# A change to a kernel

A Trainium2 kernel in Tile. Each change is traced through the code before it is run; then its result is given, and at the end why.

## The inputs

From the reference program:

~~~python
D_MODEL = 1024
BATCH = 1
SEQ = 2048
DEPTH = 1
DEC_BATCH = 1
DEC_SEQ = 2048
PAST_LEN = 128
HEAD_DIM = 64
N_HEADS = 8
N_KV_HEADS = 2
Q_PER_KV = N_HEADS // N_KV_HEADS
ATTN_WIDTH = N_HEADS * HEAD_DIM
KV_WIDTH = N_KV_HEADS * HEAD_DIM
N_FGROUPS = 8
FGROUP_DIM = 64
F_WIDTH = N_FGROUPS * FGROUP_DIM
MIX_WIDTH = ATTN_WIDTH + F_WIDTH
IN_WIDTH = ATTN_WIDTH + 2 * KV_WIDTH + ATTN_WIDTH + F_WIDTH + F_WIDTH
PLE_DIM = 256
GRID_W = 64
Q_BLOCK = 128
ROPE_THETA = 10000.0
EPS = 1e-6
kernel_name = "hybrid_gqa_fnet_encoder"
_drawn_inputs = setup_inputs
def setup_inputs(seed: int = 0) -> dict:
    key = jax.random.key(seed)
    ks = jax.random.split(key, 16)
    f32 = jnp.float32
    nrm = lambda k, shape, s: jax.random.normal(k, shape, f32) * s
    return {
        "x_prompt": nrm(ks[0], (BATCH, SEQ, D_MODEL), 1.0),
        "x_sample": nrm(ks[1], (DEC_BATCH, DEC_SEQ, D_MODEL), 1.0),
        "p_prompt": nrm(ks[2], (DEPTH, BATCH, SEQ, PLE_DIM), 1.0),
        "p_sample": nrm(ks[3], (DEPTH, DEC_BATCH, DEC_SEQ, PLE_DIM), 1.0),
        "g_norm": 1.0 + nrm(ks[4], (DEPTH, D_MODEL), 0.02),
        "w_in": nrm(ks[5], (DEPTH, D_MODEL, IN_WIDTH), D_MODEL ** -0.5),
        "g_q": 1.0 + nrm(ks[6], (DEPTH, HEAD_DIM), 0.02),
        "g_k": 1.0 + nrm(ks[7], (DEPTH, HEAD_DIM), 0.02),
        "w_fmix": nrm(ks[8], (DEPTH, N_FGROUPS, FGROUP_DIM, FGROUP_DIM), FGROUP_DIM ** -0.5),
        "w_out": nrm(ks[9], (DEPTH, MIX_WIDTH, D_MODEL), MIX_WIDTH ** -0.5),
        "g_ple": 1.0 + nrm(ks[10], (DEPTH, D_MODEL), 0.02),
        "w_ple_gate": nrm(ks[11], (DEPTH, D_MODEL, D_MODEL), D_MODEL ** -0.5),
        "w_ple": nrm(ks[12], (DEPTH, PLE_DIM, D_MODEL), PLE_DIM ** -0.5),
        "g_final": 1.0 + nrm(ks[13], (D_MODEL,), 0.02),
    }
def setup_inputs(seed=0):
    import zlib
    import numpy as np
    out = dict(_drawn_inputs(seed))
    spreads = {}
    factors = {'g_norm': 7.738,
     'g_q': 8.0,
     'g_k': 8.0,
     'g_ple': 64.0,
     'g_final': 7.503,
     'p_prompt': 2.987,
     'p_sample': 2.979,
     'w_ple_gate': 4.461,
     'w_ple': 2.982}
    for name, (base, spread) in spreads.items():
        noise = np.random.default_rng([zlib.crc32(name.encode()), seed]).standard_normal(out[name].shape)
        drawn = base * np.exp(spread * noise) if base else spread * noise
        out[name] = __import__('jax').numpy.asarray(drawn.astype(out[name].dtype))
    for name, factor in factors.items():
        out[name] = (out[name] * factor).astype(out[name].dtype)
    return out
~~~

## The kernel

This version passes the check below. Parts that the changes do not touch are left out, as marked.

~~~python
import math
from contextlib import ExitStack
import numpy as np
import concourse.bass as bass
import concourse.tile as tile
import concourse.bass_isa as bass_isa
from concourse import mybir
F32 = mybir.dt.float32
F16 = mybir.dt.float16
I32 = mybir.dt.int32
AF = mybir.ActivationFunctionType
ALU = mybir.AluOpType
AX = mybir.AxisListType
PSUM = bass.MemoryType.PSUM
SEQ = 2048
DM = 1024
NT = 16
HD = 64
EPS = 1e-6
U_SC = 2.0 ** 8
W_EXP = 14
QK_EXP = 9
V_SC = 2.0 ** -18
K_ONE = 2.0 ** 12
CAP = 5.0
FILL = 755.0
AHEAD = 13
PVG = 4
NBF = 5
NW = 16
AH = 2
FP = 2
RATE = 1.15
FIRST, SLOW = 30, 0.85
LAG = 3
P32 = 7
O4 = 6
MB = 2
PAD = 6
_E = mybir.EngineType
ALL = {_E.PE, _E.Activation, _E.DVE, _E.Pool, _E.SP}
SPLIT3 = ((0, 0), (0, 1), (1, 0))
def token_order():
    p = np.arange(64)
    order = np.zeros((NT, 128), int)
    order[0, :64] = 16 * p
    order[8, :64] = 16 * p + 8
    for t in (0, 8):
        order[t, 64:] = (SEQ - order[t, :64]) % SEQ
    order[0, 64] = SEQ // 2
    p = np.arange(128)
    for t in range(1, 8):
        order[t] = 16 * (p // 16 + 8 * (p % 16)) + t
        order[t + 8] = SEQ - order[t]
    return order
def shape_constants():
    f = np.float32
    order = token_order()
    inv = (f(10000.0) ** (-np.arange(16, dtype=f) / f(16))).astype(f)
    row = np.repeat(np.arange(32, dtype=f), 64)
    col = np.tile(np.arange(64, dtype=f), 32)
    ar, ac = row[:, None] * inv, col[:, None] * inv
# ... lines 63 to 69 left out
    for v, t in enumerate((0, 8, 1)):
        r = (order[t] - t) // 16
        for g, ms in enumerate(groups):
            for i, m in enumerate(ms):
# ... lines 74 to 76 left out
    def spectrum(g, tok):
# ... lines 78 to 80 left out
        mm = 128 - m if conj else m
        i, slot = (0, 1) if mm == 64 else (groups[g].index(mm), 0)
        for t in range(NT):
# ... lines 84 to 87 left out
            re[(2 * i + slot) * 16 + t], im[(2 * i + slot) * 16 + t] = w.real, w.imag
            if mm not in (0, 64):
# ... lines 90 to 100 left out
    c2x = np.zeros((128, 128))
    c2x[:, 0] = (a - b) / 2
    c = np.arange(64)
    a = 2 * np.pi * (np.outer(c, c) % 64) / 64
    sc = 1.0 / math.sqrt(2048 * 64)
    m12 = np.stack([np.cos(a), np.sin(a)], 1) * sc
    m12 = np.concatenate([m12, m12], -1)
    ident = np.eye(128)
    return dict(
        c_rope=np.ascontiguousarray(rope),
        c_dft1=c1.astype(f),
        c_dft2=c2.reshape(8, 128, 256).astype(f),
        c_dft2x=c2x.astype(f),
        c_m12=np.ascontiguousarray(m12.astype(f)),
        c_ident=ident.astype(f),
    )
class Build:
    def __init__(self, ctx, tc, a, y):
        self.ctx, self.tc, self.nc = ctx, tc, tc.nc
        self.a, self.y = a, y
        nc = self.nc
# ... lines 122 to 128 stand in the diff
        self.ahead = iter(())
        self.nw2k = 10
        self.sc = {}
        d = lambda n, s, t: nc.dram_tensor(n, s, t, kind="Internal").ap()
        self.qTd = [d(f"qTd{s}", (NT, 128, 8, 128), F16) for s in range(2)]
        self.kTd = [d(f"kTd{s}", (2, 128, NT // 2, 3, 128), F16) for s in range(2)]
        self.vd = [d(f"vd{s}", (2, 128, NT, 64), F32) for s in range(2)]
        self.gd = [d(f"gd{s}", (128, NT, 512), F32) for s in range(2)]
        self.gfd = [d(f"gfd{s}", (NT, 128, 512), F32) for s in range(2)]
        self.fod = [d(f"fod{s}", (NT, 128, 512), F32) for s in range(2)]
        self.agd = [d(f"agd{s}", (2, 512, SEQ), F32) for s in range(2)]
        self.bdd = d("bdd", (128, 2, 4, 128), F32)
# ... lines 141 to 149 stand in the diff
            return [-1]
        tk = [None]
        def go():
            fn()
            tk[0] = self.nflush
        (self.d1 if first else self.dq).append(go)
        return tk
    def defer_slow(self, fn):
        if self.dq is None:
            fn()
            return [-1]
        tk = [None]
        def go():
            fn()
            tk[0] = self.nflush - 1
        self.slow.append(go)
        return tk
    def run_slow(self, n):
        for _ in range(min(n, len(self.slow))):
            self.slow.pop(0)()
    def flush1(self):
# ... lines 171 to 173 left out
    def flush(self):
        self.flush1()
        q, self.dq = self.dq, []
        for fn in q:
            fn()
        self.nflush += 1
    def after(self, ticket, more=0):
        while self.dq is not None and (ticket[0] is None or self.nflush <= ticket[0] + more):
            yield None
    def keep(self, name, shape, dt=F32):
        return self.const.tile(shape, dt, name=name, tag=name)
    def rsqrt(self, x, n, u="", e=None, st=None):
        st = st or self.st
        e = e or self.nc.vector
        tl = lambda m: st.tile([128, n], F32, name=f"rs{u}{n}_{m}", tag=f"rs{u}{n}_{m}", bufs=2)
        y, hx = tl("y"), tl("hx")
        e.tensor_scalar(out=y[:].bitcast(I32), in0=x.bitcast(I32), scalar1=-0.5, scalar2=float(0x5F3759DF),
                        op0=ALU.mult, op1=ALU.add)
        e.tensor_scalar(out=hx[:], in0=x, scalar1=-0.5, scalar2=None, op0=ALU.mult)
        for it in range(3):
# ... lines 194 to 198 left out
            if e is self.nc.vector:
                e.scalar_tensor_tensor(out=w[:], in0=t[:], scalar=c, in1=y[:], op0=ALU.add, op1=ALU.mult)
            else:
                e.tensor_scalar(out=t[:], in0=t[:], scalar1=c, scalar2=None, op0=ALU.add)
                e.tensor_tensor(out=w[:], in0=t[:], in1=y[:], op=ALU.mult)
            if it == 2:
                e.tensor_tensor(out=z[:], in0=y[:], in1=w[:], op=ALU.add)
            y = z
        return y
    def pow2(self, name, m, exp):
        nc, st = self.nc, self.st
        mm = st.tile([128, 1], F32, name="p2_mm")
        nc.gpsimd.partition_all_reduce(mm[:], m, 128, bass_isa.ReduceOp.max)
        return self.pow2_all(name, mm, exp)
    def pow2_all(self, name, mm, exp):
        nc, st = self.nc, self.st
        p = st.tile([128, 1], F32, name="p2_p")
        nc.vector.tensor_scalar(out=p[:], in0=mm[:], scalar1=1e-30, scalar2=None, op0=ALU.max)
# ... lines 217 to 220 left out
        nc.vector.tensor_scalar(out=s[:].bitcast(I32), in0=p[:].bitcast(I32), scalar1=-1,
                                scalar2=(254 + exp) << 23, op0=ALU.mult, op1=ALU.add)
# ... lines 223 to 232 left out
    def weights(self, blocks, stage, ahead):
        nc, st = self.nc, self.st
        sl = {}
        def load(i):
            if i < 8 * len(blocks):
                _, src, cols, _, _ = blocks[i // 8]
                sl[i] = stage(i % 8, cols)
                nc.sync.dma_start(sl[i], src[i % 8 * 128:(i % 8 + 1) * 128, :])
# ... lines 241 to 243 left out
        for b, (name, src, cols, g, dest) in enumerate(blocks):
            mx = st.tile([128, 8], F32, name="w_mx")
            for k in range(8):
                nc.vector.tensor_reduce(out=mx[:, k:k + 1], in_=sl[8 * b + k], op=ALU.max, axis=AX.X,
                                        apply_absolute_value=True)
                yield 0.0
            if g is not None:
                m2 = st.tile([128, 8], F32, name="w_m2")
                nc.vector.tensor_tensor(out=m2[:], in0=mx[:], in1=g[:], op=ALU.mult)
                mx = m2
            m1 = st.tile([128, 1], F32, name="w_m1")
            nc.vector.tensor_reduce(out=m1[:], in_=mx[:], op=ALU.max, axis=AX.X, apply_absolute_value=True)
            mm = st.tile([128, 1], F32, name="p2_mm")
            nc.gpsimd.partition_all_reduce(mm[:], m1[:], 128, bass_isa.ReduceOp.max)
            yield 0.0
            s, i = self.pow2_all("w_" + name, mm, W_EXP)
            self.sc[name] = i
            if g is not None:
                gs = st.tile([128, 8], F32, name="w_gs")
# ... lines 263 to 265 left out
            for k in range(8):
                w = sl.pop(8 * b + k)
                f = gs[:, k:k + 1] if g is not None else s[:]
                nc.scalar.activation(dest[:, 0, k, :], w, AF.Copy, scale=f)
# ... lines 270 to 274 left out
    def weight_far(self, name, src, cols, g, pool):
        nc, st = self.nc, self.st
        sl, ahead, nk = {}, AH, src.shape[0] // 128
        def load(j):
            if j < 2 * nk:
                sl[j] = pool.tile([128, 512], F32, name="w_st", tag="w2k", bufs=self.nw2k)
                nc.sync.dma_start(sl[j][:, :cols], src[j % nk * 128:(j % nk + 1) * 128, :])
# ... lines 282 to 284 left out
        mx = st.tile([128, 8], F32, name="w_mx")
        for k in range(nk):
            load(k + ahead)
            self.defer(lambda w=sl.pop(k), k=k: nc.vector.tensor_reduce(
                out=mx[:, k:k + 1], in_=w[:, :cols], op=ALU.max, axis=AX.X, apply_absolute_value=True))
            yield
        f = [None] * nk
        def scale():
            m = mx
            if g is not None:
                m = st.tile([128, 8], F32, name="w_m2")
                nc.vector.tensor_tensor(out=m[:], in0=mx[:], in1=g[:], op=ALU.mult)
            m1 = st.tile([128, 1], F32, name="w_m1")
            nc.vector.tensor_reduce(out=m1[:], in_=m[:, :nk], op=ALU.max, axis=AX.X, apply_absolute_value=True)
            s, self.sc[name] = self.pow2("w_" + name, m1[:], W_EXP)
            f[:] = [s[:]] * nk
            if g is not None:
                gs = st.tile([128, 8], F32, name="w_gs")
                nc.vector.tensor_scalar(out=gs[:], in0=g[:], scalar1=s[:], scalar2=None, op0=ALU.mult)
                f[:] = [gs[:, k:k + 1] for k in range(nk)]
        self.defer(scale)
        self.wd[name] = nc.dram_tensor("wd_" + name, (128, 2, nk, cols), F16, kind="Internal").ap()
        for _ in range(3):
            yield
        for k in range(nk):
            load(k + nk + ahead)
            w = sl.pop(k + nk)
            o = pool.tile([128, 2, 512], F16, name="w_o", tag="w2k", bufs=self.nw2k)
            nc.scalar.activation(o[:, 0, :cols], w[:, :cols], AF.Copy, scale=f[k])
            def low(k=k, w=w, o=o):
# ... lines 315 to 317 left out
            self.defer(low)
            yield
    def embed_rows(self, pool):
        nc, st = self.nc, self.st
        src = [self.a[n].rearrange("a o (t r) d -> r (a o t) d", t=NT) for n in ("p_prompt", "p_sample")]
        self.ptd = nc.dram_tensor("ptd", (2 * NT, 128, 4, 128), F16, kind="Internal").ap()
        self.pb = self.keep("pb", [128, 2 * NT])
        tl = {}
        def load(i):
            if i < NT:
                tl[i] = pool.tile([128, 2, 256], F32, name="p_in", tag="w2k", bufs=self.nw2k)
                j = 2 * i % NT
                nc.sync.dma_start(tl[i][:], src[2 * i // NT][:, j:j + 2, :])
# ... lines 331 to 334 left out
        for i in range(NT):
            load(i + 2)
            x, b = tl.pop(i), self.pb[:, 2 * i:2 * i + 2]
            nc.vector.tensor_reduce(out=b, in_=x[:], op=ALU.max, axis=AX.X, apply_absolute_value=True)
# ... lines 339 to 341 left out
            f = st.tile([128, 2], F32, name="p_f")
            nc.vector.tensor_scalar(out=f[:].bitcast(I32), in0=b.bitcast(I32), scalar1=-1,
                                    scalar2=(254 + W_EXP) << 23, op0=ALU.mult, op1=ALU.add)
            yield
            hl = pool.tile([128, 2, 2, 256], F16, name="p_hl", tag="w2k", bufs=self.nw2k)
            for t in range(2):
                nc.scalar.activation(hl[:, t, 0, :], x[:, t, :], AF.Copy, scale=f[:, t:t + 1])
# ... lines 349 to 359 left out
    def mm(self, ps, lhs, rhs, n=512, ks=8):
        i = 0
        for k in range(ks):
            for ia, ib in SPLIT3:
                self.nc.tensor.matmul(ps, lhs(ia, k), rhs(ib, k), start=(i == 0), stop=(i == 3 * ks - 1))
                i += 1
            if k + 1 < ks:
                yield 3 * n / 2400
        yield 3 * n / 2400
# ... lines 369 to 389 left out
    def setup2(self, tmp):
        nc, a, st = self.nc, self.a, self.st
        self.gqk = []
        for n in ("g_q", "g_k"):
            gb = self.gb[n]
            m = st.tile([128, 1], F32, name="g_m")
            nc.vector.tensor_reduce(out=m[:], in_=gb[:], op=ALU.max, axis=AX.X, apply_absolute_value=True)
            s, i = self.pow2_all(n, m, QK_EXP)
            self.sc[n] = i
# ... lines 399 to 405 left out
            self.gqk.append(t)
    def channel_map(self, pool):
        nc, a = self.nc, self.a
        tl = lambda n, *s: pool.tile(list(s), F32, name=n, tag="w2k", bufs=self.nw2k)
        m12, wf, bd = tl("m12", 64, 2, 128), tl("wfm", 64, 8, 64), [tl("bd", 128, 4, 128) for _ in range(2)]
# ... lines 411 to 414 left out
        for _ in range(4):
            yield
        for v in range(2):
            ps = self.bank()
# ... lines 419 to 424 left out
    def scales(self):
        st = self.st
        for n in ("q", "kv"):
            self.inv(n)
        for n in ("q", "kv"):
            t = self.mul1("sq_" + n, self.sc["inv_" + n][:], self.sc["inv_" + n][:])
            self.sc["ms_" + n] = self.scaled("ms_" + n, t[:], 1.0 / HD)
        t = self.mul1("qk_i", self.sc["g_q"][:], self.sc["g_k"][:])
        self.sc["s_scale"] = self.scaled("s_scale", t[:], HD ** -0.5)
        self.sc["s_nscale"] = self.scaled("s_nscale", t[:], -(HD ** -0.5))
    def inv(self, n):
        self.sc["inv_" + n] = self.scaled("inv_" + n, self.sc[n][:], 1.0 / U_SC)
    def scale_f(self):
        self.inv("f")
    def scale_gf(self):
        self.inv("gf")
        self.sc["h_gf"] = self.scaled("h_gf", self.sc["inv_gf"][:], 0.5)
    def scale_ga(self):
        self.inv("ga")
        self.sc["h_ga"] = self.scaled("h_ga", self.sc["inv_ga"][:], 0.5)
    def scale_a(self):
        t = self.mul1("va_i", self.sc["inv_kv"][:], self.sc["h_ga"][:])
        self.sc["a_bound"] = t
        self.sc["a_scale"] = self.scaled("a_scale", t[:], 1.0 / V_SC)
    def scales3(self):
        for n in ("pg0", "pg1"):
            self.sc["h_" + n] = self.scaled("h_" + n, self.sc[n][:], 0.5 / U_SC)
        for n in ("wp0", "wp1"):
            h = self.scaled("h_" + n, self.sc[n][:], 0.5 * 2.0 ** -W_EXP)
            self.sc["p_" + n] = self.keep("p_" + n, [128, 2 * NT])
            self.nc.vector.tensor_scalar(out=self.sc["p_" + n][:], in0=self.pb[:], scalar1=h[:], scalar2=None,
                                         op0=ALU.mult)
    def xrow(self, s, t):
        v = self.a["x_prompt" if s == 0 else "x_sample"]
        return v.rearrange("o (t r) d -> t (o r) d", t=NT)[t]
    def project(self, P, PU, W, early, wkv, wq, wga, bg, mid):
        nc, st = self.nc, self.st
        CH, NC = 2, NT // 2
# ... lines 463 to 466 left out
        X, SU, R, HL, U, Z, QN, T1, QS, VL, RT, PQ, PK, KD, KS = ({} for _ in range(15))
        stores, stores_next = [], []
        ok = lambda j: j is not None and 0 <= j < n
# ... lines 470 to 492 left out
        def newton(iq, iu, sq):
            ms = P.tile([128, 11 * CH], F32, name="n_ms", bufs=2)
            q, u = ms[:, :10 * CH].rearrange("p (t h) -> p t h", t=CH), ms[:, 10 * CH:]
            if sq is not None:
                ss = P.tile([128, CH, 10], F32, name="q_ss", bufs=2)
# ... lines 498 to 535 left out
        def mm_q(i, tt):
            PQ[i, tt] = self.bank()
            uc = U[i]
            self.drain(self.mm(PQ[i, tt][:], lambda b, k: uc[:, tt, b, k, :], lambda b, k: W["q"][:, b, k, :]))
        def mm_kv(i, tt):
            PK[i, tt] = self.bank()
            uc = U[i]
            self.drain(self.mm(PK[i, tt][:, :256], lambda b, k: uc[:, tt, b, k, :], lambda b, k: W["kv"][:, b, k, :],
                               256))
        def mm_tile(i, tt):
# ... lines 546 to 558 left out
            def late():
                nc.vector.tensor_reduce(out=self.vmax[s][:, t:t + 1], in_=pkv[:, 128:256], op=ALU.max, axis=AX.X,
                                        apply_absolute_value=True)
                stores_next.append(lambda: nc.sync.dma_start(
                    self.vd[s][:, :, t, :].rearrange("v p d -> p v d"), vs[:, tt]))
# ... lines 564 to 595 left out
        def hi_q(i):
            t1 = T1[i]
            qs = P.tile([128, CH, 8, 2, 64], F16, name="qs", bufs=1)
            ks = P.tile([128, 2, 3, CH, 64], F16, name="ks", bufs=1)
# ... lines 600 to 603 left out
        def lo_q(i):
            s, c = steps[i]
            t1 = T1.pop(i)
            qs, ks = QS.pop(i)
# ... lines 608 to 637 left out
        def append(i):
            sweeps.append(self.sweep_chunk(*steps[i], U.pop(i), P, self.WF))
# ... lines 640 to 650 left out
        def iteration(i):
# ... lines 652 to 692 left out
            if i == n + 3:
                self.drain(bg)
                self.drain(self.ahead)
# ... lines 696 to 698 left out
        both = lambda f, i: [f(i, tt) for tt in range(CH)]
# ... lines 700 to 705 left out
        for _ in range(3):
# ... lines 707 to 713 left out
        for _ in range(4):
# ... lines 715 to 717 left out
        for _ in range(5):
# ... lines 719 to 726 left out
        for _ in range(4):
# ... lines 728 to 766 left out
    def sweep_f(self, s, c, uc, pool, W):
        nc = self.nc
        CH = 2
# ... lines 770 to 792 left out
    def sweep_ga(self, s, c, uc, pool, W):
        nc = self.nc
        CH = 2
# ... lines 796 to 814 left out
    def fourier2(self, pool, hook):
# ... lines 816 to 845 left out
        def mix(t, fT, fx):
# ... lines 847 to 859 left out
            def both():
                for y in range(2):
                    nc.vector.tensor_tensor(out=fo[y][:], in0=ps[:], in1=fo[1][:],
                                            op=ALU.subtract if y else ALU.add)
                    nc.gpsimd.tensor_tensor(out=fo[y][:], in0=fo[y][:], in1=GF.pop((t, y))[:], op=ALU.mult)
            def fin():
                for y in range(2):
                    c = 2 * (t % 8) + y
                    nc.vector.tensor_reduce(out=self.fmax[t // 8][:, c:c + 1], in_=fo[y][:], op=ALU.max,
                                            axis=AX.X, apply_absolute_value=True)
                    tiles(nc.sync.dma_start, t, y, self.fod, fo[y], False)
            self.defer(both, True)
            self.tick = self.defer(lambda: self.defer(lambda: self.defer(lambda: self.defer(fin))))
# ... lines 873 to 878 left out
        while todo:
            todo.pop(0)()
        for _ in range(3):
            yield None
        prev = iter(())
        for t in range(16):
            if t == 10:
                yield from self.after(half, 3)
                yield "half"
            loads(t + FP)
            g, c = [G.pop((t, i)) for i in range(2)], C.pop(t)
            fT = pool.tile([128, 4, 2, 128], F32, name="fT", bufs=2)
            fx = None
            for i in range(2):
                ps = self.bank()
# ... lines 894 to 896 left out
                nc.scalar.activation(fT[:, :, :, 64 * i:64 * i + 64], ps[:].rearrange("p (r y d) -> p r y d", r=4, y=2),
                                     AF.Copy, scale=self.sc["h_gf"][:])
# ... lines 899 to 901 left out
                u = next(prev, None)
                if u is not None:
                    yield u
            if t % 8 == 0:
# ... lines 906 to 908 left out
                ps = self.bank()
# ... lines 910 to 912 left out
                nc.scalar.activation(fx[:], ps[:].rearrange("p (r d) -> p r d", r=4), AF.Copy,
                                     scale=self.sc["h_gf"][:])
                yield 0.86
            prev = mix(t, fT, fx)
        yield from prev
        yield from self.after(self.tick, 3)
    def unit_order(self):
        units = []
        for s in range(2):
            a, b = [[(s, kv, t) for t in range(NT)] for kv in range(2)]
            head, tail = (a[:LAG], []) if s else ([], b[NT - LAG:])
            a, b = a[len(head):], b[:NT - len(tail)]
            mix = sorted([((i + 0.5) / len(a), 0, x) for i, x in enumerate(a)] +
                         [((i + 0.5) / len(b) + 1e-3, 1, x) for i, x in enumerate(b)])
            units += head + [x for _, _, x in mix] + tail
        return units
    def attention(self, kvp):
        nc, st = self.nc, self.st
        units = self.unit_order()
        n = len(units)
        last = {units[u][:2]: u for u in range(n)}
# ... lines 934 to 944 left out
        def load_q(u):
# ... lines 946 to 949 left out
            for b, q in enumerate((q1, q2)):
# ... lines 951 to 953 left out
        def scores(u, j):
# ... lines 955 to 957 left out
            todo = [] if j else [(kone, MR.pop(u))]
# ... lines 959 to 961 left out
            for i, (w, q) in enumerate(todo):
                for e in range(2):
                    sl = slice(64 * e, 64 * e + 64)
                    nc.tensor.matmul(S[u][e][:], w[sl], q[sl].rearrange("p h q -> p (h q)"), start=j == i == 0,
                                     stop=i + 1 == len(todo), skip_group_check=True)
            for e in range(2):
                nc.scalar.activation(p[:, e, :], S[u][e][:], AF.Exp, scale=self.sc["s_scale"][:])
            if j == 1:
                ACC[u] = pool.tile([128, 2, 512], F32, name="acc", bufs=2)
                nc.gpsimd.tensor_tensor(out=ACC[u][:], in0=P[u, 0][:], in1=p[:], op=ALU.add)
            elif j > 1:
                nc.gpsimd.tensor_tensor(out=ACC[u][:], in0=ACC[u][:], in1=p[:], op=ALU.add)
            if j == 7:
                nc.gpsimd.tensor_tensor(out=ACC[u][:, 0, :], in0=ACC[u][:, 0, :], in1=ACC[u][:, 1, :], op=ALU.add)
                del Q[u], S[u]
                if u == last[s, kv]:
                    for b in range(2):
                        del kt[s, kv, b]
        def maxima(u, k, first=False):
            s, kv, t = units[u]
            h, half = k // 2, k % 2
            if first:
                ps = [self.psX.tile([128, 512], F32, name="ps_x")[:] for _ in range(2)]
# ... lines 985 to 987 left out
            for c in range(2):
                sl = slice(64 * c, 64 * c + 64)
                nc.tensor.matmul(ps[c], Q[u][0][sl, h, :], kt[s, kv, half][sl, :, 0, :], start=True, stop=True)
            if k == 0:
                MX[u] = st.tile([128, 4, 2, 2 if first else 1], F32, name="a_mx", tag=f"a_mx{int(first)}", bufs=2)
# ... lines 993 to 996 left out
            for c, x in enumerate(ps if first else [pm[:]]):
                nc.vector.reduce_max(MX[u][:, h, half, c:c + 1], x, axis=AX.X)
            if k < 7:
                return
            mx = MX.pop(u)
            m = st.tile([128, 4], F32, name="a_m4", bufs=2)
            nc.vector.tensor_reduce(out=m[:], in_=mx[:].rearrange("p h a b -> p h (a b)"), op=ALU.max, axis=AX.X)
            M4[u] = m
        def negate(u):
            m = M4.pop(u)
            nc.scalar.activation(nm[:].rearrange("p (e c) -> p e c", e=2)[:, :, 0:4],
                                 m[:].unsqueeze(1).to_broadcast([128, 2, 4]), AF.Copy, scale=-1.0 / K_ONE)
        def max_rows(u):
            ps = self.bank()
# ... lines 1011 to 1014 left out
        def pv(u, j0):
# ... lines 1016 to 1019 left out
            for j in range(j0, j0 + PVG):
                p = P.pop((u, j))
# ... lines 1022 to 1025 left out
            if j0 + PVG == 8:
                if u == last[s, kv]:
# ... lines 1028 to 1030 left out
        def gather(u):
            o = O.pop(u)
            tb = pool.tile([128, 2, 128], F32, name="tb", bufs=1)
            at = pool.tile([128, 2, 128], F32, name="at", bufs=2)
            AT[u] = at
            ov = o[:].rearrange("p (c e q) -> p e c q", e=2, q=128)
            for e in range(2):
                nc.scalar.activation(tb[64 * e:64 * e + 64], ov[64 - 64 * e:128 - 64 * e, e], AF.Copy,
                                     scale=self.sc["a_scale"][64 - 64 * e:128 - 64 * e, :])
            def add():
                for e in range(2):
                    sl = slice(64 * e, 64 * e + 64)
                    nc.vector.scalar_tensor_tensor(out=at[sl], in0=ov[sl, e], scalar=self.sc["a_scale"][sl, :],
                                                   in1=tb[sl], op0=ALU.mult, op1=ALU.add)
            self.defer(lambda: self.defer(add))
        def sums(u):
            s, kv, t = units[u]
            acc, at = ACC.pop(u), AT.pop(u)
            av = acc[:, 0, :].rearrange("p (c e q) -> p e c q", e=2, q=128)
            ps = self.bank()
# ... lines 1051 to 1055 left out
            def store():
                nc.sync.dma_start(self.agd[s][0, kv * 256:(kv + 1) * 256, t * 128:(t + 1) * 128].rearrange(
                    "(c p) q -> p c q", p=128), at[:])
                self.passed.add((s, kv, t))
            self.defer(store)
# ... lines 1061 to 1068 left out
        nc.gpsimd.tensor_tensor(out=own[:], in0=self.ident[:, 0:4], in1=self.ident[:, 64:68], op=ALU.add)
# ... lines 1070 to 1088 left out
        fresh = {last[0, kv]: kv for kv in range(2)}
        for g in range(8 * n + 7):
# ... lines 1091 to 1099 left out
            self.drain(lead(g))
# ... lines 1101 to 1108 left out
    def mix_max(self, s):
        nc, st = self.nc, self.st
        m = st.tile([128, 4], F32, name="mx4")
        nc.vector.tensor_reduce(out=m[:, 0:1], in_=self.tmax[s][:], op=ALU.max, axis=AX.X)
        nc.vector.tensor_reduce(out=m[:, 1:2], in_=self.vmax[s][:], op=ALU.max, axis=AX.X)
        nc.vector.tensor_reduce(out=m[:, 2:3], in_=self.fmax[s][:], op=ALU.max, axis=AX.X)
        mm = st.tile([128, 4], F32, name="mx4r")
        nc.gpsimd.partition_all_reduce(mm[:, 0:3], m[:, 0:3], 128, bass_isa.ReduceOp.max)
        return mm
    def mix_scale(self, s, mm):
        nc, st = self.nc, self.st
        b = st.tile([128, 1], F32, name="mxb")
        nc.vector.tensor_scalar(out=b[:], in0=mm[:, 0:1], scalar1=mm[:, 1:2], scalar2=self.sc["a_bound"][:],
                                op0=ALU.mult, op1=ALU.mult)
        nc.vector.tensor_tensor(out=b[:], in0=b[:], in1=mm[:, 2:3], op=ALU.max)
        sc, inv = self.pow2_all(f"mix{s}", b, W_EXP)
        iv = [self.mul1(f"mixo{s}{n}", inv[:], self.sc[f"wo{n}"][:]) for n in range(2)]
        return sc, iv
    def mix(self, s, out):
        sc = []
        yield from self.after(self.defer(lambda: sc.append(self.mix_max(s))), 1)
        yield from self.after(self.defer(lambda: out.append(self.mix_scale(s, sc[0]))))
    def outp(self, pool0, ow, open_pool):
        nc, st = self.nc, self.st
        N2 = 2 * NT
        yv = [self.y[s].rearrange("o (t r) d -> t (o r) d", t=NT) for s in range(2)]
        X, M, PT, HT, IN, TK, TM = ({} for _ in range(7))
        ok = lambda t: 0 <= t < N2
        def load(t):
            ag = pool0.tile([128, 3, 4, 128], F32, name="ag", bufs=1)
            IN[t] = ag
            d = self.agd[t // NT].rearrange("a (k p) c -> a p k c", p=128)[:, :, :, t % NT * 128:(t % NT + 1) * 128]
            return [
                lambda: nc.sync.dma_start(ag[:, 0], d[0]),
                lambda: nc.sync.dma_start(ag[:, 2], d[1]),
                lambda: nc.sync.dma_start(ag[:, 1].rearrange("p k q -> p (k q)"), self.fod[t // NT][t % NT]),
                *[lambda: None] * PAD,
                lambda: TM.update({t: self.defer(lambda: nc.gpsimd.tensor_tensor(
                    out=ag[:, 0], in0=ag[:, 0], in1=ag[:, 2], op=ALU.mult))}),
            ]
        def load_x(t):
            X[t] = pool.tile([128, DM], F32, name="h", bufs=4)
            nc.sync.dma_start(X[t][:], self.xrow(t // NT, t % NT))
        def split(t):
            ag = IN.pop(t)[:, 0:2].rearrange("p a k q -> p (a k) q")
            msc = mix[t // NT][0]
            mh = pool0.tile([128, 2, 8, 128], F16, name="mh", bufs=MB)
            fT = pool0.tile([128, 2, 4, 128], F16, name="mT", bufs=MB)
            M[t] = mh, fT
            nc.scalar.activation(mh[:, 0], ag, AF.Copy, scale=msc[:])
            turn = lambda b: nc.sync.dma_start_transpose(fT[:, b], mh[:, b, 4:8, :].rearrange("p k q -> p (k q)"))
            turn(0)
            def low():
                nc.vector.scalar_tensor_tensor(out=mh[:, 1], in0=ag, scalar=msc[:], in1=mh[:, 0],
                                               op0=ALU.mult, op1=ALU.subtract)
                turn(1)
            return self.defer_slow(low)
        def load_p(t):
# ... lines 1167 to 1195 stand in the diff
            else:
                sq = pool.tile([128, DM], F16, name="sq", bufs=1)[:]
            nc.scalar.activation(sq, X[t][:], AF.Square, accum_out=ss[:, u:u + 1])
        def norm(ss):
            ms = st.tile([128, 2], F32, name="h_ms")
            e = nc.vector if self.dq is None else nc.gpsimd
            e.tensor_scalar(out=ms[:], in0=ss[:], scalar1=1.0 / DM, scalar2=EPS, op0=ALU.mult, op1=ALU.add)
            r = self.rsqrt(ms[:], 2, "h", e)
            q = st.tile([128, 1], F32, name="h_r")
            e.tensor_scalar(out=q[:], in0=r[:, 0:1], scalar1=U_SC, scalar2=None, op0=ALU.mult)
            return q, r
        def out4(t, r):
            x = X.pop(t)
            def fin():
                last = t == N2 - 1
                for i in range(1 + last):
                    sl = slice(512 * i, 512 * i + 512 if last else DM)
                    nc.vector.scalar_tensor_tensor(out=x[:, sl], in0=x[:, sl], scalar=r[:, 1:2], in1=gfin[:, sl],
                                                   op0=ALU.mult, op1=ALU.mult)
                    (nc.sync if last else nc.gpsimd).dma_start(yv[t // NT][t % NT][:, sl], x[:, sl])
            return self.defer_slow(fin)
        def out2(t, q):
            hl = pool.tile([128, 2, DM], F16, name="h_hl", bufs=1)
            HT[t] = hT = pool.tile([128, 2, 8, 128], F16, name="hT", bufs=2)
            x = X[t]
            nc.scalar.activation(hl[:, 0, :], x[:], AF.Copy, scale=q[:])
            nc.sync.dma_start_transpose(hT[:, 0, :, :], hl[:, 0, :])
            def fin():
                nc.vector.scalar_tensor_tensor(out=hl[:, 1, :], in0=x[:], scalar=q[:], in1=hl[:, 0, :],
                                               op0=ALU.mult, op1=ALU.subtract)
                nc.sync.dma_start_transpose(hT[:, 1, :, :], hl[:, 1, :])
            return self.defer_slow(fin)
        def ready(t):
            while not self.passed.issuperset((t // NT, kv, t % NT) for kv in range(2)):
                yield None
        def prep(t):
            yield from ready(t)
            for f in load(t) + (list(later) if t == 1 else []):
                f()
                yield None
            if t == NT // 2:
                yield from self.mix(1, mix)
            yield from self.after(TM.pop(t), 1)
            while MB == 1 and t - 1 in M:
                yield None
# ... lines 1241 to 1248 stand in the diff
        first = load(0)
        for f in first[:-1]:
            f()
        yield from self.after([self.nflush], 3)
        first[-1]()
        yield from self.after(TM.pop(0), 2)
        yield from self.after(split(0), 1)
        yield "go"
# ... lines 1257 to 1306 stand in the diff
    def drain(self, g):
        for _ in g:
            pass
    def interleave(self, att, fill, total, steps):
        budget, done, n, live = 0.0, 0.0, float(steps), True
        self.dq = []
        for share in att:
            if n > 0:
                budget += max(total - done - budget, 0.0) / n * share
                n -= share
            budget = min(budget, CAP)
            while budget > 0 and live:
                try:
                    us = next(fill)
                except StopIteration:
                    live = False
                    break
                if us is None:
                    break
                budget -= us
                done += us
# ... lines 1328 to 1330 left out
        self.dq = None
    def run(self):
# ... lines 1333 to 1335 left out
        pool = lambda n, b=1, **k: tc.tile_pool(name=n, bufs=b, reuse_waits="tile", **k)
        w_stack = ExitStack()
        with pool("psA", 5, space=PSUM) as self.psX, pool("A", side="right") as A:
            with pool("A1", side="right") as A1:
                u_stack = ExitStack()
                AU = u_stack.enter_context(pool("AU", side="right"))
                def early():
# ... lines 1343 to 1345 left out
                    next(self.atts)
# ... lines 1347 to 1355 left out
                held = {}
                def places(tags, m):
                    def stage(k, cols):
                        if k % m == 0:
                            tag, n = tags[k // m]
                            held[tag, k // m] = A1.tile([128, m, cols], F32, name="w_" + tag, tag=tag, bufs=n)
                        t = held[tags[k // m][0], k // m]
                        if k % m == m - 1:
                            del held[tags[k // m][0], k // m]
# ... lines 1365 to 1380 left out
                def rest():
                    wf = self.weights([block(n, wtile(n)) for n in ("f", "gf")], stage, 8)
                    for g, scale in ((wf, self.scale_f), (wf, self.scale_gf), (wga, self.scale_ga)):
                        for x in g:
                            if x == "split":
                                scale()
# ... lines 1387 to 1390 left out
                    for n in range(2):
                        c = slice(n * 512, (n + 1) * 512)
                        yield from self.weight_far(f"wo{n}", a["w_out"][0][:, c], 512, None, A1)
                        yield from self.weight_far(f"pg{n}", a["w_ple_gate"][0][:, c], 512, self.gp, A1)
                        yield from self.weight_far(f"wp{n}", a["w_ple"][0][:, c], 512, None, A1)
# ... lines 1396 to 1400 left out
        self.psX = None
# ... lines 1402 to 1404 left out
        self.psS = att_stack.enter_context(pool("psS", 2, space=PSUM))
        self.psM = att_stack.enter_context(pool("psM", 1, space=PSUM))
        self.psO = att_stack.enter_context(pool("psO", 1, space=PSUM))
# ... lines 1408 to 1411 left out
        def fill():
            self.nw2k = NW
            C0 = fill_stack.enter_context(pool("C0", side="right"))
            with pool("B", side="right") as B:
                self.bd = B.tile([128, 2, 4, 128], F32, name="bd")
                nc.sync.dma_start(self.bd[:], self.bdd)
                ow = {}
                def wload(n, k, pool):
                    if k == 0:
                        w = pool.tile([128, 2, 8, 512], F16, name="w_" + n, tag="w16")
                        ow[n] = [w[:, b] for b in range(2)]
                    for b in range(2):
                        nc.sync.dma_start(ow[n][b][:, 2 * k:2 * k + 2, :], self.wd[n][:, b, 2 * k:2 * k + 2, :])
# ... lines 1425 to 1428 left out
                def hook(n=1):
                    calls.append(n)
                    for _ in range(n if n > 1 else len(calls) % 2):
                        if wl:
                            wl.pop(0)()
                out, go = iter(()), None
                for us in self.fourier2(B, hook):
                    if us == "half":
                        out = self.outp(C0, ow, lambda: fill_stack.enter_context(pool("C", side="right")))
                        continue
                    go = go or next(out, None)
                    yield us
                hook(16)
            while not go:
                yield None
                go = next(out)
# ... lines 1445 to 1450 left out
        with pool("psD", 5, space=PSUM) as self.psX:
            self.drain(f)
        fill_stack.close()
        w_stack.close()
    def out_consts(self, pool):
        nc, a = self.nc, self.a
        wp = [pool.tile([128, 2, 2, 512], F16, name=f"wp{n}") for n in range(2)]
        gfin = pool.tile([128, DM], F32, name="gfin")
        return (wp, gfin), [lambda n=n: nc.sync.dma_start(wp[n][:], self.wd[f"wp{n}"]) for n in range(2)] + [
# ... lines 1460 to 1491 left out
~~~

## The check

Each version is built for the chip and then run in the instruction-level simulator with its race detector on. The run must end, and the outputs must be finite and agree with the reference within bounds. A version can fail by a data race, a semaphore race, a deadlock, NaN or inf, wrong values, a read of memory that it has not written, or a refusal by the build. The simulator fills memory that was never written with NaN and refuses most reads of bytes that still belong to an earlier tile. Tile gives a tile its slot at its first write; tiles of one tag take their slots in the order in which the code first writes them, while other ready work may be reordered; a deadlock over slots is found when the kernel is built.

## Change 1, to the kernel above

~~~diff
--- before.py
+++ after.py
@@ -122,7 +122,9 @@
         ep = ctx.enter_context
         self.const = ep(tc.tile_pool(name="const", bufs=1))
         self.st = ep(tc.tile_pool(name="st", bufs=2))
-        self.psF = ep(tc.tile_pool(name="psF", bufs=3, space=PSUM))
+        self.psF = ep(tc.tile_pool(name="psF", bufs=1, space=PSUM))
+        self.psG = ep(tc.tile_pool(name="psG", bufs=2, space=PSUM))
+        self.grouped = False
         self.psX, self.nx = None, 0
         self.dq, self.d1, self.nflush, self.bg = None, [], 0, iter(())
         self.slow, self.passed, self.step = [], set(), 0
@@ -141,9 +143,16 @@
         self.wd = {}
     def bank(self):
         self.nx += 1
-        if self.psX is not None and self.nx % 8 < 5:
-            return self.psX.tile([128, 512], F32, name="ps_x")
-        return self.psF.tile([128, 512], F32, name="ps_f")
+        if self.grouped:
+            p, n = (self.psF, "ps_f") if self.psX is None else (self.psG, "ps_g")
+        elif self.psX is not None and self.nx % 8 < 5:
+            p, n = self.psX, "ps_x"
+        else:
+            p, n = (self.psF, "ps_f") if self.nx % (8 if self.psX is not None else 3) % 5 == 2 else (self.psG, "ps_g")
+        return p.tile([128, 512], F32, name=n)
+    def group_bank(self):
+        p, n = (self.psX, "ps_x") if self.psX is not None else (self.psG, "ps_g")
+        return p.tile([128, 512], F32, name=n)
     def defer(self, fn, first=False):
         if self.dq is None:
             fn()
@@ -1167,29 +1176,51 @@
             PT[t] = pool.tile([128, 4, 128], F16, name="pT", bufs=2)
             nc.sync.dma_start(PT[t][:], self.ptd[t])
         def out1(t, n):
-            ps = self.bank()
             mh, fT = M[t]
-            yield from self.mm(ps[:], lambda b, k: mh[:, b, k, :] if k < 4 else fT[:, b, k - 4, :], lambda b, k: ow[f"wo{n}"][b][:, k, :])
-            x = X[t]
-            TK[t] = self.defer(lambda: nc.vector.scalar_tensor_tensor(
-                out=x[:, n * 512:(n + 1) * 512], in0=ps[:], scalar=mix[t // NT][1][n][:], in1=x[:, n * 512:(n + 1) * 512],
-                op0=ALU.mult, op1=ALU.add), True)
+            def fin(ps):
+                x = X[t]
+                nc.vector.scalar_tensor_tensor(
+                    out=x[:, n * 512:(n + 1) * 512], in0=ps[:], scalar=mix[t // NT][1][n][:],
+                    in1=x[:, n * 512:(n + 1) * 512], op0=ALU.mult, op1=ALU.add)
+                return 0.0
+            return (lambda b, k: mh[:, b, k, :] if k < 4 else fT[:, b, k - 4, :],
+                    lambda b, k: ow[f"wo{n}"][b][:, k, :], fin)
         def out3(t, n):
-            sl = slice(n * 512, (n + 1) * 512)
-            ps = self.bank()
-            yield from self.mm(ps[:], lambda b, k: HT[t][:, b, k, :], lambda b, k: ow[f"pg{n}"][b][:, k, :])
-            th = pool.tile([128, 512], F32, name="th", bufs=1)
-            nc.scalar.activation(th[:], ps[:], AF.Tanh, scale=self.sc[f"h_pg{n}"][:])
-            pp = self.bank()
-            for _ in self.mm(pp[:], lambda b, k: PT[t][:, 2 * b + k, :], lambda b, k: wp[n][:, b, k, :], ks=2):
-                pass
-            x, h = X[t], self.sc[f"p_wp{n}"][:, t:t + 1]
-            def fin():
-                nc.vector.scalar_tensor_tensor(out=pp[:], in0=th[:], scalar=1.0, in1=pp[:], op0=ALU.add, op1=ALU.mult)
-                nc.vector.scalar_tensor_tensor(out=x[:, sl], in0=pp[:], scalar=h, in1=x[:, sl],
-                                               op0=ALU.mult, op1=ALU.add)
-            TK[t] = self.defer(fin)
-            yield 1.28
+            hT = HT[t]
+            def fin(ps):
+                sl = slice(n * 512, (n + 1) * 512)
+                th = pool.tile([128, 512], F32, name="th", bufs=1)
+                nc.scalar.activation(th[:], ps[:], AF.Tanh, scale=self.sc[f"h_pg{n}"][:])
+                pp = self.bank()
+                self.drain(self.mm(pp[:], lambda b, k: PT[t][:, 2 * b + k, :], lambda b, k: wp[n][:, b, k, :], ks=2))
+                x, h = X[t], self.sc[f"p_wp{n}"][:, t:t + 1]
+                def last():
+                    nc.vector.scalar_tensor_tensor(out=pp[:], in0=th[:], scalar=1.0, in1=pp[:], op0=ALU.add,
+                                                   op1=ALU.mult)
+                    nc.vector.scalar_tensor_tensor(out=x[:, sl], in0=pp[:], scalar=h, in1=x[:, sl],
+                                                   op0=ALU.mult, op1=ALU.add)
+                TK[t] = self.defer(last)
+                return 1.48
+            return (lambda b, k: hT[:, b, k, :], lambda b, k: ow[f"pg{n}"][b][:, k, :], fin)
+        def slot(up):
+            low = held.pop() if held else None
+            if up is not None:
+                up = (self.group_bank(), *up)
+                held.append(up)
+            i = 0
+            for k in range(8):
+                for ia, ib in SPLIT3:
+                    for g, sl, a, z in ((up, slice(0, 64), i == 0, False), (low, slice(64, 128), False, i == 23)):
+                        if g is not None:
+                            nc.tensor.matmul(g[0][:], g[1](ia, k)[sl], g[2](ib, k)[sl], start=a, stop=z,
+                                             skip_group_check=True)
+                    i += 1
+                    if i in (8, 16):
+                        yield 1.728
+            n = self.nflush
+            yield 1.728 + (low[3](low[0]) if low is not None else 0.0)
+            if self.dq is not None and self.nflush == n:
+                yield None
         def square(t, u, ss):
             if u == 0:
                 sq = pool.tile([128, 2, DM], F16, name="h_hl", bufs=1)[:, 0, :]
@@ -1241,8 +1272,38 @@
             tm.append(split(t))
         def along(g, pr):
             for us in g:
-                next(pr, None)
+                for _ in range(3 if us else 0):
+                    next(pr, None)
+                poll()
                 yield us
+        def poll():
+            while due and (self.dq is None or self.nflush >= due[0][0]):
+                due.pop(0)[1]()
+        def wait(d, t):
+            while t not in d:
+                yield None
+                poll()
+            yield from self.after(d.pop(t))
+        def middle(t):
+            ss = st.tile([128, 2], F32, name="h_ss")
+            if not (ok(t) and ok(t - 2)):
+                nc.gpsimd.memset(ss[:], 1.0)
+            if ok(t - 2):
+                yield from self.after(TK[t - 2])
+                square(t - 2, 1, ss)
+                PT.pop(t - 2)
+                HT.pop(t - 2)
+            if ok(t):
+                square(t, 0, ss)
+            q, r = norm(ss)
+            def late():
+                if ok(t):
+                    tk[t] = out2(t, q)
+                if ok(t - 2):
+                    t4[t - 2] = out4(t - 2, r)
+            due.append((self.nflush + 4, late))
+            if self.dq is None:
+                poll()
         mix = []
         yield from self.mix(0, mix)
         yield from ready(0)
@@ -1257,50 +1318,29 @@
         pool = open_pool()
         (wp, gfin), later = self.out_consts(pool)
         load_x(0)
-        t4, tm = [-1], []
+        held, due, tm, tk, t4 = [], [], [], {}, {}
+        self.grouped = True
         for t in range(N2 + 2):
-            ss = st.tile([128, 2], F32, name="h_ss")
-            if not (ok(t) and ok(t - 2)):
-                nc.gpsimd.memset(ss[:], 1.0)
             pr = prep(t + 1) if ok(t + 1) else iter(())
             if ok(t):
-                yield from along(out1(t, 0), pr)
-            if ok(t - 2):
-                yield from self.after(tf)
-                square(t - 2, 1, ss)
-            if ok(t):
-                yield from along(out1(t, 1), pr)
+                yield from along(slot(out1(t, 0)), pr)
+                if t == 1:
+                    yield from middle(0)
+                yield from along(slot(out1(t, 1)), pr)
+                load_p(t)
                 M.pop(t)
             if ok(t - 1):
-                yield from self.after(tk)
-            if ok(t):
-                load_p(t)
+                yield from wait(tk, t - 1)
+                yield from along(slot(out3(t - 1, 0)), pr)
+            elif t:
+                yield from along(slot(None), pr)
+            if t:
+                yield from middle(t)
             if ok(t - 1):
-                yield from along(out3(t - 1, 0), pr)
-            if ok(t):
-                yield from self.after(TK[t])
-                square(t, 0, ss)
-            q, r = norm(ss)
-            t3, tn, o4 = t4, [self.nflush], ok(t - 2)
-            for i, us in enumerate(along(out3(t - 1, 1), pr) if ok(t - 1) else [0.0] * 8):
-                if o4 and i >= O4 and (self.dq is None or self.nflush > tn[0] + 3):
-                    t4, o4 = out4(t - 2, r), False
-                yield us
-            if self.dq is not None and ok(t - 1):
-                yield from self.after(tn, 3)
-            if o4:
-                t4 = out4(t - 2, r)
-            if ok(t - 1):
-                PT.pop(t - 1)
-                HT.pop(t - 1)
-                tf = TK[t - 1]
-            if t == 0:
-                for _ in range(4):
-                    yield None
-            if ok(t):
-                tk = out2(t, q)
+                yield from along(slot(out3(t - 1, 1)), pr)
             if ok(t + 1):
-                yield from self.after(t3)
+                if ok(t - 3):
+                    yield from wait(t4, t - 3)
                 load_x(t + 1)
                 yield from pr
                 yield from self.after(tm.pop())
~~~

### Trace

1. The diff, hunk by hunk.
- Hunk 1: `psF` goes from 3 banks to 1; new `psG` with 2 banks; flag `grouped`.
- Hunk 2: `bank()` picks among `ps_x`, `ps_f` and `ps_g`; new `group_bank()` uses `ps_g`, or `ps_x` when `psX` is set.
- Hunk 3: `out1` and `out3` return (lhs, rhs, fin). New `slot` issues 24 matmuls on operand partitions 0:64 for the new group `up` and 24 on 64:128 for the previous group `low`, alternately, then calls `fin` of `low`. The add in `out1` is no longer deferred.
- Hunk 4: `along` steps `prep` three times per yield; new `poll`, `wait`, `middle` (tags `h_ss`, `h_hl`, `sq`, `h_r`).
- Hunk 5: the main loop is rebuilt from slots; `self.grouped = True`.

2. PSUM total. During attention `psF` 1 + `psG` 2 + `psS` 2 + `psM` 1 + `psO` 1 pool buffers, where `psF` 3 stood before: the sum 1 + 2 = 3 is unchanged. With `psA` or `psD`: 5 + 3 = 8 banks. No growth.

3. `bank()` before grouping. With `psX` set, `nx % 8` in 5, 6, 7 gives `% 5` = 0, 1, 2, hence g, g, f. With `psX` None, `nx % 3` = 0, 1, 2 gives g, g, f. The period of three over three banks matches the old rotation, where the banks come free in order. One shift: `maxima(first)` uses `psX` directly, untouched.

4. Group arithmetic. A group gets `start=True` at `i == 0` of its upper slot, and `stop` at `i == 23` of its lower slot, which carries `start=False`. Each `k` and SPLIT3 term is contracted over 0:64 plus 64:128, so the sum is complete. Does `up`'s start clear `low`'s bits? The Trainium skill, "PSUM — Partial Sum Buffer", says the first matmul clears only its own bank, and `up` and `low` are two live tiles in different banks. The bits survive.

5. Row tiles in one bank. The same page warns that two row tiles writing one bank at once collide. Within a slot the 0:64 tile writes `up`'s bank and the 64:128 tile writes `low`'s: no clash. At a slot boundary, group G gets its last upper matmul (slot s, i=23), then `low(F)` i=23, then `up(H)` i=0, then G's first lower matmul. So two matmuls of `slot` lie between, one on rows 64:128 and one on rows 0:64. `up(H)` uses the same rows as G's last upper matmul and follows it there. In the first slot `low` is None: up(A,23), up(B,0), low(A,0), only one matmul between, counting those of `slot`. In `slot(None)` at t=32 there is no `up`; before it stand up(G,23), low(F,23), and F=out3(31,0) then issues six full-row `pp` matmuls. The passing `scores` alternates row tiles between two banks and never changes row tile in one bank, so it says nothing here. No semaphore between up(G) and low(G) is printed; queue order and the intervening matmuls separate them. This stays open as a possible bank conflict.

6. Slot order with real indices. t=0: A=out1(0,0) up; B=out1(0,1) up, A finishes; `load_p(0)`. t=1: out1(1,0) up, B finishes; `middle(0)` squares X[0] after both adds; out1(1,1); `wait(tk,0)` yields and polls until `nflush+4` releases `out2(0,q)`; out3(0,0) up, out1(1,1) finishes; `middle(1)`; out3(0,1) up. t=2: out1(2,0) up finishes out3(0,1) and sets `TK[0]` anew; `middle(2)` waits `self.after(TK[0])`, then squares. Every square follows its writers in trace order. `PT[t-1]` is read last at the first slot of t+1 and popped in `middle(t+1)`; `load_p(t+1)` with 2 buffers is traced after that deferred-free matmul read.

7. `ps_g` with 2 slots, `psX` None. Slot s writes G_s first, whose slot was G_{s-2}'s; its `fin` read was traced at the end of slot s-1. G_{s-1} is still open in the other bank. The matmul waits on an ACT or DVE read that depends only on work traced earlier: no cycle. At the switch into grouping, earlier `ps_g` tiles must have readers not behind new PE work; those attention lines are left out.

8. `ps_f` with 1 slot. While grouped and `psX` None, `pp`, `max_rows` and `sums` all take `ps_f`. `pp` is read by the deferred `last`. `slot` yields after `fin`, with `1.728 + 1.48`; control returns to `interleave`, then to the attention step, before or after the flush. If `sums` or `max_rows` first-writes a new `ps_f` tile before `last` is traced, PE waits on `last`, which depends on `th` and `pp`, both traced earlier. It blocks if a DVE instruction ahead of `last` needs the new matmul. Where the flush sits (lines 1091 to 1099) and how `sums` reads its bank are left out; no cycle follows from printed lines.

9. `th` with 1 buffer. `fin` of out3(t,0) defers `last`; the next slot's `fin` writes a new `th`. `if self.dq is not None and self.nflush == n: yield None` forces a break and so a flush between them. With `dq` None `defer` runs at once. Closed by that line.

10. After attention, `psX` = `psD`: groups take `ps_x` (5 slots), `pp` takes `ps_g`. A held group in `ps_g` at the switch finishes in the next slot; its `pp` takes the other `ps_g` slot, whose group was read already. No cycle.

11. `mh`/`mT` with MB=2. M[t]'s last read is now the lower half of out1(t,1), in the third slot of iteration t. For t=0 it lies in the first slot of t=1, while `prep(2)` reaches `split(2)` into mh(0)'s slot. `along` gives three steps per yield; `prep` has 3 + 6 + 1 load yields plus waits, so `split(2)` comes after nine steps of that slot, whose matmuls are all traced by the third yield. For later t, mh(t+1) replaces mh(t-1), long finished.

12. `h` with 4 buffers: `load_x(t+1)` replaces X[t-3], after `wait(t4, t-3)`. `hT` with 2 buffers: `out2(t)` fires 4 flushes after `middle(t)`; HT[t-2] was last read in the first slot of t. `h_hl` with 1 buffer: `square(t,0)` follows `wait(tk,t-1)` for t≥2. At t=1, `middle(0)` squares, `out2(0)` completes through `wait(tk,0)`, then `middle(1)`. In order. `q` and `r` with 2 buffers: the late of t is consumed by `wait(tk,t)` before `middle(t+1)`.

13. Tail. t=32: out3(31,0), `middle(32)`, out3(31,1). t=33: `slot(None)` finishes it, `middle(33)` queues `out4(31)`. With `dq` None `poll()` runs it at once. The tail is drained under `psD` after `self.dq = None`, as `last = t == N2 - 1` work sits in `self.drain(f)`; this corrects step 5: the `slot(None)` call falls at t=33. `ss` is memset for edge trips.

14. Weighing. Arithmetic, slot reuse and tail order close on printed lines. Open points: the change of row tile inside one bank (step 5), separated by an intervening matmul on the same rows and in-order completion, and the single `ps_f` slot (step 8). Neither is shown to fail. The riskiest access is the first lower matmul of a group; the tuple order `(up, ...), (low, ...)` in `slot`, which puts `up(H)` before it, separates it. The forecast is a pass, with a bank conflict next most likely.

Verdict before the run: it passes the check (chance of passing: 57 in 100).

### Result

The version failed with a data race.

~~~text
PsumBankConflict: PSUM bank conflict (core 0): PE WRITE(ps_g_10387) and the earlier PE WRITE(ps_g_10387) both use PSUM bank 2, partitions 0-31, and nothing orders them: the earlier instruction is PE instruction #10579 and engine PE is only synchronized with PE instructions through #10531. PSUM collision: two Tensor Engine matmuls from different row tiles (stationary operands at SBUF partitions 0 and 64, tiling mode 64x128) write the same PSUM bank quadrant (partitions 0-127 and 0-127) without ordering. The PE array runs different row tiles of one tiling mode concurrently; on trn2 this is NRT error 1004 (PSUM_COLLISION) at 4 or more fp32 columns per matmul and silently wrong sums at 1-2 columns.
Prior Instruction I-10415 :  PE Matmult out=[dt.float32@ps_g_10387_set:[[512, 128], [1, 512]]] in=[dt.float16@w_wo0_8663_set+3584:[[8192, 64], [1, 512]], dt.float16@mT_10103_set+896:[[1024, 64], [1, 128]]] start_tensor_calc=False stop_tensor_calc=False tile_size=(64, 128) tile_position=(0, 0) ldweights=False 
Current Instruction I-10433 :  PE Matmult out=[dt.float32@ps_g_10387_set:[[512, 128], [1, 512]]] in=[dt.float16@w_wo0_8663_set+524288:[[8192, 64], [1, 512]], dt.float16@mh_10102_set+131072:[[2048, 64], [1, 128]]] start_tensor_calc=False stop_tensor_calc=False tile_size=(64, 128) tile_position=(64, 0) ldweights=False 
~~~

## Trying a fix

Step 5 already named this access and left it open. The message's prior I-10415 is A's upper matmul at i=23 (`mT` +896), and I-10433 is A's lower matmul at i=0, both in ps_g_10387. The intervening up(B,0) is no synchronization, so the clock stays at #10531. A semaphore-ordered read between the halves must supply it.

~~~diff
--- before.py
+++ after.py
@@ -1211,5 +1211,5 @@
             for k in range(8):
                 for ia, ib in SPLIT3:
-                    for g, sl, a, z in ((up, slice(0, 64), i == 0, False), (low, slice(64, 128), False, i == 23)):
+                    for g, sl, a, z in ((up, slice(0, 64), i == 0, i == 23), (low, slice(64, 128), False, i == 23)):
                         if g is not None:
                             nc.tensor.matmul(g[0][:], g[1](ia, k)[sl], g[2](ib, k)[sl], start=a, stop=z,
@@ -1218,4 +1218,7 @@
                     if i in (8, 16):
                         yield 1.728
+            if up is not None:
+                seen = st.tile([128, 1], F32, name="p2_mm")
+                nc.scalar.activation(seen[:], up[0][:, 0:1], AF.Copy)
             n = self.nflush
             yield 1.728 + (low[3](low[0]) if low is not None else 0.0)
~~~

The ScalarE read of one column waits for the 24 upper matmuls, and the first lower matmul, which overwrites what was read, waits for that read. This orders the row tiles in every group. Stopping and resuming with `start=False` is what `scores` already does. The scratch reuses tag `p2_mm`, so no new space is asked for. The remaining risk is a fault hidden behind this early stop, such as the single `ps_f` slot or the moved deferrals. Chance of passing: 66 in 100.

The patched version passed the check.

The run confirms that waits through a ScalarE read cure the conflict; the patched version was not run on a chip. While `psX` is None, later groups likely had order already from `ps_g` slot reuse, so there the read likely repeats an order that already stood. The overlap of a group's first lower matmul with its last upper one is given up. The first lower matmul carries `start=False`, so it adds to the column that was read and does not overwrite it; as a write to that column it must still wait for the read. The early stop was not tested alone. "must supply it" is too strong: separate banks, summed afterwards, would do too.

## Why change 1 failed

The rule is in the message and in the Trainium skill, "PSUM — Partial Sum Buffer": different row tiles of one tiling mode run concurrently, and software must synchronise their writes to one bank quadrant. Queue order does not do this. At 512 columns a chip can raise error 1004, so a real overlap does harm. Before the change each group of `out1` and `out3` was one run of full-row matmuls in `self.mm`, with no second row tile in its bank.

The trace in hindsight. Step 5 reached the place and even noted "In the first slot `low` is None: up(A,23), up(B,0), low(A,0), only one matmul between" and "No semaphore between up(G) and low(G) is printed". It left the point open. Step 14 then leaned on "the tuple order `(up, ...), (low, ...)` in `slot`, which puts `up(H)` before it, separates it". That assumed that an intervening matmul and in-order completion keep two row tiles apart. The page that step 5 cited asks for software synchronisation, and no such wait stood in `slot` for the first group. The forecast should have been a failure by a bank conflict. Step 5's `slot(None)` at t=32 was false; step 13 corrected it to t=33. The single `ps_f` slot of step 8 remains in the patched version, which passes.

To carry over. When a change lets matmuls from different row tiles of one tiling mode write the same PSUM bank and quadrant, as a group split across operand partitions 0:64 and 64:128 does, find the semaphore wait or explicit drain that separates the last write of one row tile from the first write of the other, on every trip and on the first especially, or give each row tile its own bank; TensorE queue order and a matmul in between do not count.
